# A change to a kernel

A Trainium2 kernel in raw Bass. Each change is traced through the code before it is run; then its result is given, and at the end why.

## The inputs

From the reference program:

~~~python
D_MODEL = 1024
BATCH = 1
SEQ = 256
DEPTH = 2
N_MIXERS = 2
N_SSM_LAYERS = (DEPTH + 1) // 2
N_ATTN_LAYERS = DEPTH // 2
SSM_WIDTH = D_MODEL
SSM_GROUP = 16
SSM_GROUPS = SSM_WIDTH // SSM_GROUP
SSM_STATE = 64
DT_MIN = 1e-3
DT_MAX = 1e-1
HEAD_DIM = 128
N_HEADS = D_MODEL // HEAD_DIM
ATTN_WIDTH = N_HEADS * HEAD_DIM
ROT_DIM = HEAD_DIM // 4
ROPE_THETA = 500000.0
MOBA_BLOCK = 256
MOBA_TOPK = 3
Q_CHUNK = 128
NORM_EPS = 1e-6
MLA_HEADS = 8
MLA_NOPE = 64
MLA_ROPE = 32
MLA_V = 64
MLA_Q_RANK = 256
MLA_KV_RANK = 128
Q_BLOCK = 128
CONV_CH = 512
CONV_WIDTH = 31
RET_HEADS = 4
RET_DK = 128
RET_DV = 256
RET_CHUNK = 128
FFN_HIDDEN = -(-8 * D_MODEL // (3 * 256)) * 256
N_BRANCH = 3
ROPE_BASE = 10000.0
EPS = 1e-6
IN_SPLITS = (MLA_Q_RANK, MLA_KV_RANK, MLA_ROPE, 2 * CONV_CH,
             RET_HEADS * RET_DK, RET_HEADS * RET_DK, RET_HEADS * RET_DV, RET_HEADS * RET_DV,
             N_BRANCH * D_MODEL)
_drawn_inputs = setup_inputs
def setup_inputs(seed=0):
    out = dict(first_inputs(seed))
    for name, value in second_inputs(seed + 1).items():
        if name != "x":
            out[name + "_2"] = value
    return out
def setup_inputs(seed=0):
    import zlib
    import numpy as np
    out = dict(_drawn_inputs(seed))
    spreads = {}
    factors = {'norm_g': 3.538,
     'ssm_a_re': 43.493,
     'ssm_b_glu': 8.0,
     'attn_q_gain': 8.0,
     'attn_k_gain': 8.0,
     'ln_ffn_post_2': 16.783,
     'mla_q_norm_2': 21.819,
     'mla_kv_norm_2': 8.0,
     'conv_ln_g_2': 22.512,
     'conv_ln_b_2': 23.856,
     'ret_gn_g_2': 27.552,
     'ln_mix_post_2': 8.0,
     'ln_ffn_pre_2': 3.658,
     'conv_b_dw_2': 8.0,
     'ret_decay_logits_2': 29.72}
    for name, (base, spread) in spreads.items():
        noise = np.random.default_rng([zlib.crc32(name.encode()), seed]).standard_normal(out[name].shape)
        drawn = base * np.exp(spread * noise) if base else spread * noise
        out[name] = __import__('jax').numpy.asarray(drawn.astype(out[name].dtype))
    for name, factor in factors.items():
        out[name] = (out[name] * factor).astype(out[name].dtype)
    return out
~~~

## The kernel

This version passes the check below. Parts that the changes do not touch are left out, as marked.

~~~python
import math
from contextlib import ExitStack
import numpy as np
import concourse.bass as bass
from concourse import mybir
F32 = mybir.dt.float32
F32R = mybir.dt.float32r
I32 = mybir.dt.int32
ALU = mybir.AluOpType
ACT = mybir.ActivationFunctionType
AX = mybir.AxisListType.X
P = 128
SEQ = 256
TT = SEQ // P
D = 1024
DT = D // P
# ... lines 17 to 37 left out
FCH = 256
# ... lines 39 to 82 left out
    half = dim // 2
# ... lines 84 to 86 left out
C_ID, C_MASK = 0, 128
# ... lines 88 to 96 left out
NORMS = ["hn", "h1"] + [f"L{l}.{n}" for l in range(DEPTH2) for n in ("h", "h2")]
# ... lines 98 to 126 left out
def build(nc, stream, consts, x_in, ssm_ab, ssm_ldt, ssm_bc, rows, qk_gain, positions, decay, conv_p, lat_gain, out):
# ... lines 128 to 142 left out
    with ctx:
        def sb(name, shape, dt=F32, scope=None):
            return (scope or ctx).enter_context(nc.sbuf_tensor(name, shape, dt))
        def sem(name):
            return ctx.enter_context(nc.semaphore(name))
# ... lines 148 to 170 left out
        before = [max((m for m in range(n) if place[m] == place[n]), default=None) for n in range(NS)]
# ... lines 172 to 182 left out
        ident = const[:, C_ID:C_ID + P]
        xT = sb("x_T", [P, TT, D])
        hT = sb("h_T", [P, TT, D])
# ... lines 186 to 198 left out
        f_hi = sb("act_F_hi", [P, DT, SEQ], F32R)
        f_lo = sb("act_F_lo", [P, DT, SEQ], F32R)
# ... lines 201 to 295 left out
        turned_bank = [ctx.enter_context(nc.psum_tensor(f"turned{i}", [P, 512], F32)) for i in range(2)]
        mixed_bank = [ctx.enter_context(nc.psum_tensor(f"mixed{i}", [P, 512], F32)) for i in range(2)]
# ... lines 298 to 320 left out
        turned = sem("turned_ready")
        turned_hi = sem("turned_hi_made")
        turned_lo = sem("turned_lo_made")
        mixed = sem("mixed_ready")
        dt_exp = sem("dt_exp")
# ... lines 326 to 331 stand in the diff
        decay_exp = sem("decay_exp")
        angles = sem("angles")
        sines = sem("sines")
# ... lines 335 to 404 left out
        ret_g_gained = sem("ret_g_gained")
# ... lines 406 to 414 left out
        mix_scaled = sem("mix_scaled")
# ... lines 416 to 435 left out
        mix_at, turn_at = {}, {}
        no_high = []
        def highs(n):
            return n + 1 - sum(m <= n for m in no_high)
# ... lines 440 to 450 left out
        def reader_of(name, t):
            l, kind, i = split_name(name)
            n = 2 * i + t + 1
            return {
# ... lines 455 to 464 left out
                "mla_o.": (mla_weighed, 4 * l + n), "conv_o.": (conv_weighed, 4 * l + n),
                "ret_o.": (ret_weighed, 4 * l + n),
                "out.": (mix_scaled, 4 * l + n), "down.": (ffn_scaled, 4 * l + n),
# ... lines 468 to 477 stand in the diff
        def gain_row(eng, name):
            n = gain_no[name]
            eng.wait_ge(gain_in[n % 2], 16 * (n // 2))
# ... lines 481 to 490 left out
        def bank_of(eng, name, t):
            c = table[name]
            if t == 0 and name in tiled:
                eng.wait_ge(first_tile, tiled[name])
# ... lines 495 to 503 stand in the diff
        def conv_part(b):
            return conv_F[:, 2 * b:2 * b + 2, PAD:PAD + SEQ]
        def glu_part(i, t):
# ... lines 507 to 509 left out
        def _(pe):
# ... lines 511 to 513 left out
            def whole_slot(s, par, first, last, tiles=range(TT)):
                pe.wait_ge(raw_in[place[pos]], landed(pos))
                w = s["width"]
                for t in tiles:
# ... lines 518 to 520 left out
                    for kk in range(s["nk"]):
                        k = s["k"] + kk
                        i = pe.matmul(acc[par][t][:, 0:w], f0[:, k, t * P:(t + 1) * P], whole(pos, slice(kk * w, (kk + 1) * w)),
                                      start=first and kk == 0, stop=last and kk == s["nk"] - 1)
                return i
            def wait_turned(n):
                if n > DT // 2:
                    pe.wait_ge(turned_lo, n - DT // 2)
                else:
                    pe.wait_ge(turned_hi, n)
# ... lines 531 to 597 left out
            def by_tile(n, before):
                nonlocal pos
                a = pos
                for t in range(TT):
                    for j in range(n):
                        pos = a + j if t else a
                        for step in before.get((t, j), ()):
                            step()
                        name = slots[a + j]["chunk"]
                        i = tile_slot(a + j, t)
                        if t == TT - 1:
                            i.then_inc(slot_used, 1)
                        elif name in tiled and a + j == table[name]["end"] - 1:
                            i.then_inc(first_tile, 1)
                for j in range(n):
                    name = slots[a + j]["chunk"]
                    acc_user[table[name]["par"]] = name
                pos = a + n
            def turn_tile(name, t, half, src, ready):
                n = len(turn_at)
                turn_at[f"{name}.{t}.{half}"] = (n, pos)
                if n >= 2:
                    wait_turned(n - 1)
                pe.wait_ge(*ready(t, half))
# ... lines 622 to 629 stand in the diff
                if mix_user[n % 2]:
                    pe.wait_ge(mix_user[n % 2][0], mix_user[n % 2][1])
                mix_user[n % 2] = (who, value)
                return mixed_bank[n % 2]
            def turn(name, ktiles, src, ready, feeds=False, behind=1, begin=0):
                start = len(turn_at)
# ... lines 636 to 642 left out
                for k in range(begin, ktiles, 2):
                    n = len(turn_at)
                    turn_at[f"{name}.{k // 2}"] = (n, pos)
                    if n >= 2:
                        wait_turned(n - 1)
                    for t in range(TT):
                        who, value = ready(t, k)
# ... lines 650 to 652 left out
                    i.then_inc(turned, 1)
# ... lines 654 to 657 left out
            def split_made():
                wait_turned(len(turn_at))
            def tiles_of(tensor):
                return lambda t, k: tensor[:, t, k * P:(k + 1) * P]
            pe.wait_ge(consts_in, 16)
            pe.wait_ge(col_rows_in, 32)
            pe.transpose(mixed_bank[0][:, 0:2 * DT], col_rows[:, :], const[0:2 * DT, C_ID:C_ID + 2 * DT]).then_inc(cols_turned, 1)
# ... lines 665 to 677 left out
            def taps(qd):
# ... lines 679 to 690 left out
                i.then_inc(mixed, 1)
                turned_b(qd, 0)
            def turned_b(qd, n):
# ... lines 694 to 697 left out
                i.then_inc(mixed, 1)
            def turned_taps_and_b(qd):
# ... lines 700 to 703 left out
                i.then_inc(mixed, 1)
                for n in range(1, 4):
                    turned_b(qd, n)
            def turned_u(qd):
# ... lines 708 to 711 left out
                i.then_inc(mixed, 1)
# ... lines 713 to 752 left out
            def turned_y(part):
                for t in range(TT):
                    pe.wait_ge(y_landed[part], 16 * TT)
# ... lines 756 to 760 left out
                i.then_inc(mixed, 1)
            def glu_slot(part):
                pe.wait_ge(y_lo_made, part + 1)
# ... lines 764 to 806 left out
            turned_y(3)
            glu_slot(2)
            def turner(name, src, ready):
# ... lines 810 to 824 stand in the diff
                    h, done = i - 1, base + i
                    if i < n_heads:
                        pe.wait_ge(*roped(i))
                        b = mix(f"{tag}.qk{i}", qk_copied, done + 1)
                        for n, src in enumerate((src_q, src_k)):
                            for t in range(TT):
                                x = pe.transpose(b[0:dk, (2 * n + t) * P:(2 * n + t + 1) * P], src(t, i), ident)
                        x.then_inc(mixed, 1)
                    gap()
                    if i > 0:
                        pe.wait_ge(probs_scaled, 2 * done)
                        b = mix(f"{tag}.pt{h}", probs_T_copied, done)
                        for qt in range(TT):
                            for kt in range(qt + 1 if masked else TT):
                                n = kt + qt if masked else 2 * kt + qt
                                x = pe.transpose(b[:, n * P:(n + 1) * P], probs[:, h % 2, qt, kt * P:(kt + 1) * P], ident)
                        x.then_inc(mixed, 1)
                    if i < n_heads:
                        pe.wait_ge(qk_copied, done + 1)
# ... lines 844 to 848 left out
                        x.then_inc(mixed, 1)
                    for step in ahead[0:1] if i == n_heads else ():
                        step()
                    gap()
                    for step in ahead[1:2] if i == n_heads else ():
                        step()
                    if i > 0 and (masked or h % 2):
                        pe.wait_ge(probs_T_copied, done)
# ... lines 857 to 861 left out
            def attn_product(h, probs):
                pe.wait_ge(v_copied, 2 * (h // 4) + 2)
                b = mix(f"attn.o{h}", *((outs_copied, h + 1) if h < HEADS - 2 else (attn_rows, h - HEADS // 2 + 2)))
                pt = a_pt[:, h % 2, :, :, :].rearrange("p a b c -> p (a b c)")
                pe.matmul(b[:, 0:SEQ], vT[:, 0, h * HD:(h + 1) * HD], pt[:, 0:SEQ], start=True, stop=False)
                pe.matmul(b[:, P:SEQ], vT[:, 1, h * HD:(h + 1) * HD], pt[:, SEQ:CAUSAL], start=False, stop=True).then_inc(mixed, 1)
            heads("attn", HEADS, HD, lambda t, h: qT[:, t, h * HD:(h + 1) * HD], lambda t, h: kT[:, t, h * HD:(h + 1) * HD],
# ... lines 869 to 878 stand in the diff
                split_made()
                run(12)
                pe.wait_ge(mla_roped, 2 * TT * (l + 1))
# ... lines 882 to 885 left out
                def mla_product(h, _):
                    n = len(turn_at)
                    turn_at[f"L{l}.mla.pair{h // 2}"] = (n, pos)
                    wait_turned(n - 1)
                    for kt in range(TT):
                        for e in range(2):
                            x = pe.matmul(turned_bank[n % 2][MV * e:MV * (e + 1), 0:SEQ], mv[:, kt, h - 1 + e, :],
                                          m_pt[:, e, kt, :, :].rearrange("p q k -> p (q k)"), start=(kt == 0),
                                          stop=(kt == TT - 1), skip_group_check=True)
                    x.then_inc(turned, 1)
                fillers = [36]
                def turned_ret_qk(h):
# ... lines 898 to 902 left out
                    x.then_inc(mixed, 1)
# ... lines 904 to 910 left out
                for t in range(TT):
# ... lines 912 to 917 left out
                    x.then_inc(turned, 1)
                run(2)
                pe.wait_ge(ret_v_copied, 4 * (l + 1))
                for h in range(RH + 1):
                    if h < RH:
# ... lines 923 to 927 left out
                        x.then_inc(mixed, 1)
                    if h > 0:
# ... lines 930 to 935 left out
                        x.then_inc(mixed, 1)
                wait_turned(turn_at[f"L{l}.cback1"][0] + 1)
                for n in range(2):
# ... lines 939 to 943 left out
                    x.then_inc(mixed, 1)
# ... lines 945 to 947 left out
                def turn_ro(k):
                    fed.append(len(turn_at) + 1)
                    turn(f"L{l}.ro", k + 2, tiles_of(hT), lambda t, k: (ret_rows, 4 * l + 2 * (k // 4) + t + 1), begin=k)
# ... lines 951 to 963 left out
                go, have = turner(f"L{l}.merged", lambda t, k: gates[:, 0, t, k * P:(k + 1) * P],
                                  lambda t, half: (merged, 4 * l + 2 * half + t + 1))
                by_tile(2, {(0, 1): [go(0, 0)], (1, 0): [go(1, 0)], (1, 1): [go(0, 1)]})
# ... lines 967 to 974 stand in the diff
                for kk in range(2):
                    for t in range(TT):
                        x = pe.transpose(b[:, kk * SEQ + t * P:kk * SEQ + (t + 1) * P],
                                         ffn_h[:, 0, t * FCH + kk * P:t * FCH + (kk + 1) * P], ident)
                x.then_inc(mixed, 1)
# ... lines 980 to 984 left out
                by_tile(4, {})
                if l + 1 < DEPTH2:
                    go, have = norm_turner(f"L{l + 1}.h", 4 + 2 * l)
            assert pos == NS, (pos, NS)
        @block.sync
        def _(sp):
# ... lines 991 to 1015 left out
            for s, d in enumerate(slots):
# ... lines 1017 to 1035 left out
                sp.dma_start(whole(s, slice(0, n)), src).then_inc(*loaded(s))
# ... lines 1037 to 1042 left out
        def _(act):
            pos = 0
            def make_hi(s):
# ... lines 1046 to 1051 left out
                act.activation(high(s, slice(0, n)), whole(s, slice(0, n)), ACT.Copy).then_inc(hi_made, 1)
            splits = splitter(make_hi)
            def take(name):
                n, p = mix_at[name]
                splits(p + AHEAD)
                act.wait_ge(mixed, n + 1)
# ... lines 1058 to 1064 left out
            def turn_hi(name, dst, ktiles, scale=1.0, k0=0, begin=0, ahead=AHEAD):
                for k in range(begin, ktiles, 2):
                    n, p = turn_at[f"{name}.{k // 2}"]
                    splits(p + ahead)
                    act.wait_ge(turned, n + 1)
                    nk = min(2, ktiles - k)
                    act.activation(dst[:, k0 + k:k0 + k + nk, :], turned_bank[n % 2][:, 0:nk * SEQ].rearrange("p (k t) -> p k t", t=SEQ),
                                   ACT.Copy, scale=scale).then_inc(turned_hi, 1)
            last_squares = None
            def squares(src, total, done, value, scale=1.0, out=junk):
# ... lines 1075 to 1077 left out
                act.activation(out[:, 0:src.shape[1]], src, ACT.Square, scale=scale, accum_out=total).then_inc(done, 1)
                last_squares = (done, value)
            norms_squared = Count()
            norms_squared.n = TT
            def norm_square(name, t, half, ready, value):
                act.wait_ge(ready, value)
# ... lines 1084 to 1089 stand in the diff
                act.wait_ge(turned, n + 1)
                act.activation(f_hi[:, 4 * half:4 * half + 4, t * P:(t + 1) * P],
                               turned_bank[n % 2][:, :].rearrange("p (k t) -> p k t", t=P),
                               ACT.Copy, scale=scale).then_inc(turned_hi, 1)
            def evac(name, tiles=range(TT)):
                l, kind, i = split_name(name)
                cols = slice(i * 512, (i + 1) * 512)
                odd = slice((i % 2) * 512, (i % 2 + 1) * 512)
# ... lines 1098 to 1100 left out
                for t in tiles:
                    b = bank_of(act, name, t)
                    read, value = who[t][0], who[t][1]
                    if kind == "ssm_in." and i < 2:
                        act.wait_ge(norm_roots, 1)
                        act.activation(uT[:, t, cols], b, ACT.Copy, scale=stats_of("hn", 6)[:, 2 + t:3 + t]).then_inc(read, 1)
# ... lines 1107 to 1117 left out
                    elif kind == "attn_in." and i < 6:
                        act.activation(vT[:, t, odd], b, ACT.Copy).then_inc(read, 1)
                    elif kind == "attn_in.":
                        act.activation(z_heads(i, t), b, ACT.Tanh, scale=0.5).then_inc(attn_z_tanh, 1)
                    elif kind == "lat.":
                        a = stats_of(f"L{l}.lat", 8)
                        act.activation(cT[:, t, :], b, ACT.Copy).then_inc(read, 1)
# ... lines 1125 to 1127 left out
                    elif kind == "glu." and i == 0:
                        act.activation(conv_part(t), b.rearrange("p (k t) -> p k t", t=SEQ), ACT.Copy, scale=0.5).then_inc(read, 1)
                    elif kind == "glu.":
                        act.activation(conv_t[:, t, :], b, ACT.Tanh, scale=0.5).then_inc(read, 1)
                    elif kind == "uq.":
                        act.activation(mq[:, t, 4 * i:4 * i + 4, :], b.rearrange("p (h d) -> p h d", h=4), ACT.Copy).then_inc(read, 1)
                    elif kind == "ukv.":
                        v = b.rearrange("p (h d) -> p h d", h=4)
                        act.activation(mk[:, t, 4 * i:4 * i + 4, 0:NOPE], v[:, :, 0:NOPE], ACT.Copy)
                        act.activation(mv[:, t, 4 * i:4 * i + 4, :], v[:, :, NOPE:NOPE + MV], ACT.Copy).then_inc(read, 1)
                    elif kind == "ret." and i < 4:
                        act.activation(rv[:, t, odd], b, ACT.Copy).then_inc(read, 1)
# ... lines 1140 to 1164 left out
            def gained(k):
                n = turn_at[f"hn.{k // 2}"][0]
                act.wait_ge(turned, n + 1)
# ... lines 1168 to 1170 left out
                x.then_inc(turned_hi, 1)
# ... lines 1172 to 1229 left out
            def order_u(qd):
                act.wait_ge(u_sub_in[qd % 2], 16 * (qd // 2 + 1))
                if qd > 0:
                    act.wait_ge(mixed, mix_at[f"ssm{qd - 1}.u"][0] + 1)
                act.activation(u_by_group[:, :, :, :], u_sub[:, qd % 2, :, :].rearrange("p m (g c) -> p g m c", c=GROUP), ACT.Copy).then_inc(u_ordered, 1)
            def group_u(qd):
# ... lines 1236 to 1238 left out
                act.activation(u_group_F[:, qd % 2, :, :], b[:, :].rearrange("p (g k) -> p g k", k=P), ACT.Copy).then_inc(u_groups_copied, 1)
# ... lines 1240 to 1306 left out
            tile_hi("yg", 1, 1, 0.125, 4)
# ... lines 1308 to 1313 left out
            def normed_tail(name, x_at):
# ... lines 1315 to 1320 left out
                    norm_square(name, 0, 1, x_updated, x_at + 3)
                else:
                    splits(end)
# ... lines 1324 to 1337 stand in the diff
                end = pos + table[f"L{l}.{kind}1"]["n"]
                splits(end + 3)
                evac(f"L{l}.{kind}1", [0])
                splits(end + 4)
                x_at = 8 * l + (kind == "down.") * 4
# ... lines 1343 to 1355 stand in the diff
            def heads(tag, n_heads, dk, qk, probs, probs_t, stt, base, masked, gap, extra, out, ahead=()):
                def keys(t):
                    return slice(0, P) if masked and t == 0 else slice(0, SEQ)
                def divide(h):
                    act.wait_ge(sums_inverted, base + h + 1)
                    for t in range(TT):
                        act.activation(probs[:, h % 2, t, keys(t)], probs[:, h % 2, t, keys(t)], ACT.Copy,
                                       scale=stt[:, h % 2, 4 + t:5 + t]).then_inc(probs_scaled, 1)
                for i in range(n_heads + 1):
                    if i < n_heads:
                        b = take(f"{tag}.qk{i}")
                        act.activation(qk[0:dk, i % 2, :], b[0:dk, :], ACT.Copy).then_inc(qk_copied, 1)
# ... lines 1368 to 1373 left out
                    if i > 0:
                        b = take(f"{tag}.pt{i - 1}")
                        n = CAUSAL if masked else TT * SEQ
                        act.activation(probs_t[:, (i - 1) % 2, :, :, :].rearrange("p a b c -> p (a b c)")[:, 0:n], b[:, 0:n],
                                       ACT.Copy).then_inc(probs_T_copied, 1)
# ... lines 1379 to 1397 left out
            def attn_hi_of(a, n, gated):
                act.wait_ge(attn_rows, gated)
                act.activation(f_hi[:, a:a + n, :], gF[:, a:a + n, :], ACT.Copy, scale=0.5).then_inc(attn_hi, 1)
            def attn_gap(i, half):
                run(1)
            def attn_out(h):
                if h < HEADS - 2:
# ... lines 1405 to 1408 left out
                    act.activation(gF[:, h, :], b[:, 0:SEQ], ACT.Copy).then_inc(outs_copied, 1)
# ... lines 1410 to 1419 left out
            for l in range(DEPTH2):
# ... lines 1421 to 1441 left out
                def mla_out(h):
                    if h % 2:
                        n, p = turn_at[f"L{l}.mla.pair{h // 2}"]
                        splits(p + AHEAD)
                        act.wait_ge(turned, n + 1)
                        act.activation(mo_hi[:, h // 2, :], turned_bank[n % 2][:, 0:SEQ], ACT.Copy).then_inc(turned_hi, 1)
# ... lines 1448 to 1462 left out
                for h in range(RH):
                    b = take(f"L{l}.ro{h}")
                    o = (rqT, rkT)[h // 2][:, :, (h % 2) * RDV:(h % 2 + 1) * RDV]
                    act.activation(o, b[:, :].rearrange("p (t e) -> p t e", t=TT), ACT.Copy).then_inc(ret_o_copied, 1)
# ... lines 1467 to 1484 left out
                act.activation(cf_hi[:, :, :].rearrange("p k t -> p (k t)"), flat, ACT.Copy, scale=0.5).then_inc(conv_hi, 1)
# ... lines 1486 to 1491 left out
                for c in range(HT // 2 + 1):
                    if c < HT // 2:
                        run(4)
                    if c == 1:
                        act.activation(h2_hi[:, 0:2, :].rearrange("p k t -> p (k t)"), take(f"L{l}.f0")[:, :],
                                       ACT.Copy, scale=0.5).then_inc(hid_hi, 1)
                    elif c > 1:
                        act.wait_ge(ffn_hid, FFN_F * l + c - 1)
                        act.activation(h2_hi[:, 2 * c - 2:2 * c, :].rearrange("p k t -> p (k t)"), ffn_h[:, (c - 1) % 2, :],
                                       ACT.Copy, scale=0.5).then_inc(hid_hi, 1)
# ... lines 1502 to 1507 left out
        def _(dve):
            count = Count()
            pos = 0
            def make_lo(s):
# ... lines 1512 to 1515 left out
                dve.tensor_tensor(low(s, slice(0, n)), whole(s, slice(0, n)), high(s, slice(0, n)).bitcast(F32),
                                  ALU.subtract).then_inc(lo_made, 1)
            splits = splitter(make_lo)
            def take(name):
                n, p = mix_at[name]
                splits(p + AHEAD)
                dve.wait_ge(mixed, n + 1)
# ... lines 1523 to 1529 left out
            def turn_lo(name, hi, lo, ktiles, scale=1.0, k0=0, begin=0, ahead=AHEAD):
                for k in range(begin, ktiles, 2):
                    n, p = turn_at[f"{name}.{k // 2}"]
                    splits(p + ahead)
                    dve.wait_ge(turned_hi, highs(n))
                    nk = min(2, ktiles - k)
                    dve.scalar_tensor_tensor(out=lo[:, k0 + k:k0 + k + nk, :].rearrange("p k t -> p (k t)"),
                                             in0=turned_bank[n % 2][:, 0:nk * SEQ], scalar=scale,
                                             in1=hi[:, k0 + k:k0 + k + nk, :].rearrange("p k t -> p (k t)").bitcast(F32),
                                             op0=ALU.mult, op1=ALU.subtract).then_inc(turned_lo, 1)
            def stt(o, a, s, b, op0=ALU.mult, op1=ALU.mult):
                return dve.scalar_tensor_tensor(out=o, in0=a, scalar=s, in1=b, op0=op0, op1=op1)
            def tt(o, a, b, op):
                return dve.tensor_tensor(o, a, b, op)
            def ts(o, a, s1_, s2_, op0, op1=None):
                return dve.tensor_scalar(o, a, s1_, s2_, op0, op1) if op1 else dve.tensor_scalar(o, a, s1_, s2_, op0)
            def cmul(o_r, o_i, a_r, a_i, b_r, b_i, w):
# ... lines 1547 to 1551 left out
                tt(o_r, w[0], w[1], ALU.subtract).then_inc(dve_steps, count())
                tt(o_i, w[2], w[3], ALU.add).then_inc(dve_steps, count())
                dve.wait_ge(dve_steps, count.n)
            def apply_norm(no, gain, t):
# ... lines 1556 to 1563 stand in the diff
                dve.wait_ge(turned_hi, highs(n))
                part = (slice(None), slice(4 * half, 4 * half + 4), slice(t * P, (t + 1) * P))
                stt(f_lo[part], turned_bank[n % 2][:, :].rearrange("p (k t) -> p k t", t=P), scale,
                    f_hi[part].bitcast(F32), ALU.mult, ALU.subtract).then_inc(turned_lo, 1)
            def evac(name, tiles=range(TT)):
                l, kind, i = split_name(name)
                cols = slice(i * 512, (i + 1) * 512)
                odd = slice((i % 2) * 512, (i % 2 + 1) * 512)
# ... lines 1572 to 1590 left out
                for t in tiles:
# ... lines 1592 to 1620 left out
                    elif kind in ("out.", "down."):
                        dve.wait_ge(post_sums, 8 * l + (kind == "down.") * 4 + 2 * i + t + 1)
                        g = gain_row(dve, f"L{l}.mix_post" if kind == "out." else f"L{l}.ffn_post")
                        tt(hT[:, t, cols], b, g[:, cols], ALU.mult).then_inc(read, 1)
                    elif kind == "ffn." and i == 0:
                        part = slice(t * FCH, (t + 1) * FCH)
                        dve.wait_ge(ffn0_tanh, TT * l + t + 1)
                        stt(ffn_t[:, 0, part], ffn_t[:, 0, part], 1.0, b[:, 0:FCH], ALU.add).then_inc(dve_steps, count())
                        dve.wait_ge(dve_steps, count.n)
                        tt(ffn_h[:, 0, part], ffn_t[:, 0, part], b[:, FCH:2 * FCH], ALU.mult).then_inc(read, 1)
# ... lines 1631 to 1641 left out
            def reduced(ang, turns_w, both):
                n = ang.shape[1]
                for c, quarter in enumerate((0.25, 0.0)):
                    ts(turns_w[:, c * n:(c + 1) * n], ang, 1.0 / TWO_PI, quarter, ALU.mult, ALU.add).then_inc(dve_steps, count())
                dve.wait_ge(dve_steps, count.n)
                ts(turns_w, turns_w, ROUND, ROUND, ALU.add, ALU.subtract).then_inc(dve_steps, count())
# ... lines 1648 to 1836 left out
            def y_lo(part):
                b = mixed_bank[mix_at[f"y{part}"][0] % 2]
                dve.wait_ge(y_hi_made, part + 1)
                two = slice(2 * part, 2 * part + 2)
                stt(f_lo[:, two, :].rearrange("p k t -> p (k t)"), b[:, :], 0.5,
                    f_hi[:, two, :].rearrange("p k t -> p (k t)").bitcast(F32), ALU.mult, ALU.subtract).then_inc(y_lo_made, 1)
# ... lines 1843 to 1874 left out
            def y_gated(part):
                dve.wait_ge(y_landed[part], 16 * TT)
                dve.wait_ge(y_hi_made, part + 1)
# ... lines 1878 to 1891 left out
            def glu_bias(i, t):
                tt(glu_part(i, t), bank_of(dve, f"glu.{i}", t), gain_row(dve, "b_glu")[:, halves[i]], ALU.add).then_inc(glu_biased, 1)
            def glu_gate(i, t):
                dve.wait_ge(glu_tanh, 2 * t + i + 1)
                stt(yT[:, t, halves[i]], glu_part(i, t), 1.0, yT[:, t, halves[i]], ALU.add).then_inc(glu_rows, 1)
# ... lines 1897 to 1904 left out
            tile_lo("yg", 0, 1, 0.125, 2)
# ... lines 1906 to 1908 left out
            tile_lo("yg", 1, 0, 0.125, 3)
            glu_gate(1, 1)
            tile_lo("yg", 1, 1, 0.125, 4)
# ... lines 1912 to 1916 left out
            def normed_tail(name, last, gain):
                nonlocal pos
                no, end = NORMS.index(name), pos + 4
                splits(end)
                for chunk in last:
# ... lines 1922 to 1935 stand in the diff
                dve.wait_ge(mix_scaled if kind == "out." else ffn_scaled, 4 * l + 3 + t)
                dve.wait_ge(post_roots, 4 * l + (kind == "down.") * 2 + t + 1)
                for e in halves:
                    stt(xT[:, t, e], hT[:, t, e], a[:, 6 + t:7 + t], xT[:, t, e], ALU.mult, ALU.add).then_inc(x_normed, 1)
            def post_normed_tail(name, l, kind, gain):
# ... lines 1941 to 1945 left out
                residual(l, kind, 0)
                splits(end + 4)
                if name:
# ... lines 1949 to 1965 stand in the diff
                for t in range(TT):
                    dve.wait_ge(squares_made, 2 * e + t + 1)
                    dve.tensor_reduce(a[:, 4 * t:4 * t + 4], sq[:, t, :].rearrange("p (h d) -> p h d", d=HD), AX, ALU.add).then_inc(squares_summed, 1)
            def qk_rows(i):
                part = slice((i % 2) * 512, (i % 2 + 1) * 512)
                return [(qT, kT)[i // 2][:, t, part].rearrange("p (h d) -> p h d", d=HD) for t in range(TT)]
# ... lines 1972 to 1980 left out
            def qk_rope(i):
# ... lines 1982 to 1995 left out
                for t in range(TT):
                    tt(v[t][:, :, 0:half], w[t][0], w[t][1], ALU.subtract).then_inc(dve_steps, count())
# ... lines 1998 to 2025 left out
            def attn_lo_of(a, n, made):
                dve.wait_ge(attn_hi, made)
                flat = [x[:, a:a + n, :].rearrange("p h q -> p (h q)") for x in (f_lo, gF, f_hi)]
                stt(flat[0], flat[1], 0.5, flat[2].bitcast(F32), ALU.mult, ALU.subtract).then_inc(attn_lo, 1)
            def gate_pair(k):
                dve.wait_ge(outs_copied, 2 * k + 2)
                dve.wait_ge(attn_z_silu, k + 1)
                part = gF[:, 2 * k:2 * k + 2, :].rearrange("p h q -> p (h q)")
                tt(part, part, szF[:, 2 * k:2 * k + 2, :].rearrange("p h q -> p (h q)"), ALU.mult).then_inc(attn_rows, 1)
# ... lines 2035 to 2133 left out
            for l in range(DEPTH2):
# ... lines 2135 to 2246 left out
                for c in range(HT // 2 + 1):
                    if c < HT // 2:
                        run(4)
                    if c > 0:
                        dve.wait_ge(hid_hi, HT // 2 * l + c)
                        hid = ffn_h[:, (c - 1) % 2, :] if c > 1 else mixed_bank[mix_at[f"L{l}.f0"][0] % 2][:, :]
                        stt(h2_lo[:, 2 * c - 2:2 * c, :].rearrange("p k t -> p (k t)"), hid, 0.5,
                            h2_hi[:, 2 * c - 2:2 * c, :].rearrange("p k t -> p (k t)").bitcast(F32), ALU.mult,
                            ALU.subtract).then_inc(hid_lo, 1)
# ... lines 2256 to 2258 left out
        def _(pool):
            count = Count()
            def tt(o, a, b, op):
                return pool.tensor_tensor(o, a, b, op)
            def load_gain(n):
                if n >= 4:
                    pool.wait_ge(GAINS[n - 2][1], GAINS[n - 2][2])
                pool.dma_start(gains[:, n % 2, :], rows[n, :].partition_broadcast(P)).then_inc(gain_in[n % 2], 16)
            def roots(o, sums, size, done):
# ... lines 2268 to 2270 left out
                tt(o, o, minus_half[:, 0:width], ALU.pow).then_inc(done, 1)
            def root_of_sums(a, t, done):
# ... lines 2273 to 2275 left out
                tt(a[:, 6 + t:7 + t], a[:, 4 + t:5 + t], minus_half[:, 0:1], ALU.pow).then_inc(done, 1)
            def root_of_norm(no, t, sums):
                pool.wait_ge(norm_sums, TT + 4 * (no - 1) + sums)
# ... lines 2279 to 2288 left out
            def squared_turn(o, x, done=None):
# ... lines 2290 to 2292 left out
                tt(o[:, 0, :], v[:, 2, :], v[:, 3, :], ALU.subtract).then_inc(pool_steps, count())
                pool.wait_ge(pool_steps, count.n)
                last = pool.tensor_scalar(o[:, 1, :], par[:, 14, :], 2.0, None, ALU.mult)
                if done:
                    last.then_inc(done, 1)
# ... lines 2298 to 2307 left out
            while 4 * n < NSUB:
# ... lines 2309 to 2313 left out
                tt(turn[:, 0, :, n:2 * n], w0[:, 0], w1[:, 1], ALU.subtract).then_inc(pool_steps, count())
                tt(turn[:, 1, :, n:2 * n], w1[:, 0], w0[:, 1], ALU.add).then_inc(pool_steps, count())
                pool.wait_ge(pool_steps, count.n)
                if n == 2:
                    a = stats_of("hn", 6)
                    pool.wait_ge(norm_sums, TT)
                    roots(a[:, 2:4], a[:, 0:2], D, norm_roots)
# ... lines 2321 to 2328 left out
            pool.dma_start(lgw[:, 5, :], decay.partition_broadcast(P)).then_inc(qk_gain_in, 16)
            load_gain(2)
            load_gain(3)
# ... lines 2332 to 2338 stand in the diff
                pool.wait_ge(squares_summed, 2 * n + 2)
                a = stats_of(f"qk{i}", 16)
                roots(a[:, 8:16], a[:, 0:8], HD, qk_roots)
            load_gain(5)
            for l in range(DEPTH2):
# ... lines 2344 to 2358 left out
                tt(ret_g[:, :, :], ret_g[:, :, :], g.unsqueeze(1).broadcast_to([P, TT, D]), ALU.mult).then_inc(ret_g_gained, 1)
# ... lines 2360 to 2374 left out
                for kind in ("out.", "down."):
                    a = stats_of(f"L{l}.{kind}post", 8)
                    no = 2 * l + (kind == "down.")
                    for t in range(TT):
                        pool.wait_ge(post_sums, 4 * no + 3 + t)
# ... lines 2380 to 2462 left out
~~~

## The check

Each version is built for the chip and then run in the instruction-level simulator with its race detector on. The run must end, and the outputs must be finite and agree with the reference within bounds. A version can fail by a data race, a semaphore race, a deadlock, NaN or inf, wrong values, a read of memory that it has not written, or a refusal by the build. The simulator fills memory that was never written with NaN and refuses most reads of bytes that still belong to an earlier tile. The race detector takes semaphore waits and drains, with what follows from them, as order. Queue order serves between TensorE's matmuls and transposes, except in the row-tile case below; on another engine it does not order a compute instruction's write after an earlier compute instruction's read, whatever the distance. It also counts as data races, when nothing orders them, two engines on one PSUM bank and 32-partition quadrant, reads included; two matmuls from different row tiles of one tiling mode into one bank and quadrant; and two Pool instructions in which different Q7 cores both read or both write the same 16 partitions, the cores being counted from each operand's start partition. A wait on an engine's compute instruction covers its earlier compute instructions. Most reads of SBUF or PSUM bytes last written under another tensor's name are refused, padding included.

## Change 1, to the kernel above

~~~diff
--- before.py
+++ after.py
@@ -326,6 +326,8 @@
         norm_sums = sem("norm_sums")
         norm_roots = sem("norm_roots")
         rows_normed = sem("rows_normed")
+        late_hi = sem("late_quarters_hi")
+        late_lo = sem("late_quarters_lo")
         ssm_rates = sem("ssm_rates")
         ssm_mag = sem("ssm_mag")
         decay_abs = sem("decay_abs")
@@ -468,10 +470,10 @@
                 "ffn.": (ffn0_hid, TT * l + t + 1) if i == 0 else (ffn_gated if t == 0 else ffn_hid, FFN_F * l + i),
             }[kind]
         GAINS = [("norm0", None, 0), ("d_skip", None, 0), ("b_glu", glu_biased, 4),
-                 ("norm1", rows_normed, 4)]
+                 ("norm1", rows_normed, 8)]
         for l in range(DEPTH2):
-            GAINS += [(f"L{l}.mix_pre", rows_normed, 8 + 8 * l), (f"L{l}.gn", ret_g_gained, l + 1),
-                      (f"L{l}.mix_post", mix_scaled, 4 * l + 4), (f"L{l}.ffn_pre", rows_normed, 12 + 8 * l),
+            GAINS += [(f"L{l}.mix_pre", rows_normed, 16 + 16 * l), (f"L{l}.gn", ret_g_gained, l + 1),
+                      (f"L{l}.mix_post", mix_scaled, 4 * l + 4), (f"L{l}.ffn_pre", rows_normed, 24 + 16 * l),
                       (f"L{l}.ffn_post", ffn_scaled, 4 * l + 4)]
         gain_no = {g[0]: n for n, g in enumerate(GAINS)}
         gain_in = [sem(f"gain_in{i}") for i in range(2)]
@@ -495,9 +497,12 @@
             else:
                 eng.wait_ge(slot_used, c["end"])
             return acc[c["par"]][t][:, 0:c["width"]]
-        def normed(no, t, half):
-            return 4 * (no - 1) + 2 * t + half + 1
+        def normed(no, t, quarter):
+            return 8 * (no - 1) + 4 * t + quarter + 1
         halves = [slice(h * (D // 2), (h + 1) * (D // 2)) for h in range(2)]
+        quarters = [slice(q * (D // 4), (q + 1) * (D // 4)) for q in range(4)]
+        def late_quarter(name, t, q):
+            return 4 * (NORMS.index(name) - 1) + 2 * t + q - 1
         def z_heads(i, t):
             a = 4 * (i - 6) + 2 * t
             return szF[:, a:a + 2, :].rearrange("p h q -> p (h q)")
@@ -622,8 +627,25 @@
                 for kk in range(4):
                     i = pe.transpose(turned_bank[n % 2][:, kk * P:(kk + 1) * P], src(t, 4 * half + kk), ident)
                 i.then_inc(turned, 1)
+            def turn_quarter(name, t, q, ready):
+                if q < 2:
+                    n = len(turn_at)
+                    turn_at[f"{name}.{t}.{q}"] = (n, pos)
+                    wait_turned(n - 1)
+                    b, done = turned_bank[n % 2], turned
+                else:
+                    b, done = mix(f"{name}.{t}.{q}", late_lo, late_quarter(name, t, q)), mixed
+                pe.wait_ge(*ready(t, q))
+                for kk in range(2):
+                    i = pe.transpose(b[:, kk * P:(kk + 1) * P], hT[:, t, (2 * q + kk) * P:(2 * q + kk + 1) * P], ident)
+                i.then_inc(done, 1)
             def tile_ready(name, t, half):
                 wait_turned(turn_at[f"{name}.{t}.{half}"][0] + 1)
+            def quarter_ready(name, t, q):
+                if q < 2:
+                    tile_ready(name, t, q)
+                else:
+                    pe.wait_ge(late_lo, late_quarter(name, t, q))
             def mix(name, who, value):
                 n = len(mix_at)
                 mix_at[name] = (n, pos)
@@ -810,15 +832,19 @@
                 return (lambda t, half: lambda: turn_tile(name, t, half, src, ready),
                         lambda t, half: lambda: tile_ready(name, t, half))
             def norm_turner(name, no):
-                return turner(name, tiles_of(hT), lambda t, half: (rows_normed, normed(no, t, half)))
+                ready = lambda t, q: (rows_normed, normed(no, t, q))
+                return (lambda t: [lambda q=q: turn_quarter(name, t, q, ready) for q in range(4)],
+                        lambda t, q: lambda: quarter_ready(name, t, q))
             go, have = turner("yg", tiles_of(yT), lambda t, half: (glu_rows, 2 * t + half + 1))
             by_tile(2, {(0, 0): [lambda: pe.wait_ge(y_lo_made, PARTS)], (1, 1): [go(0, 0)]})
             by_tile(4, {(0, 0): [go(0, 1), have(0, 0)], (0, 1): [go(1, 0)], (0, 2): [have(0, 1)],
                         (1, 0): [have(1, 0), go(1, 1)], (1, 2): [have(1, 1)]})
+            def quarters_had(go, have, begin):
+                return {(0, 0): begin + [have(0, 0)], (0, 1): [have(0, 1)], (0, 2): [have(0, 2)], (0, 3): [have(0, 3)] + go(1),
+                        (1, 0): [have(1, 0)], (1, 1): [have(1, 1)], (1, 2): [have(1, 2)], (1, 3): [have(1, 3)]}
             go, have = norm_turner("h1", 1)
-            by_tile(4, {(1, 3): [go(0, 0), go(0, 1)]})
-            by_tile(4, {(0, 0): [have(0, 0)], (0, 2): [have(0, 1)], (0, 3): [go(1, 0), go(1, 1)],
-                        (1, 0): [have(1, 0)], (1, 2): [have(1, 1)]})
+            by_tile(4, {(1, 3): go(0)})
+            by_tile(4, quarters_had(go, have, []))
             run(ATTN_AHEAD - 4)
             def heads(tag, n_heads, dk, src_q, src_k, qk, probs, probs_t, base, masked, roped, gap, product, ahead=()):
                 for i in range(n_heads + 1):
@@ -869,10 +895,9 @@
                   a_qk, a_p, a_pt, 0, True, lambda h: (attn_qk_roped, 4 * (h // 4) + 4), attn_gap, attn_product)
             go, have = norm_turner("L0.h", 2)
             by_tile(4, {(0, 0): [lambda: pe.wait_ge(attn_lo, HEADS // 2 - 1)], (0, 2): [lambda: pe.wait_ge(attn_lo, HEADS // 2 + 1)],
-                        (1, 3): [go(0, 0), go(0, 1)]})
+                        (1, 3): go(0)})
             for l in range(DEPTH2):
-                by_tile(4, {(0, 0): [go(0, 0), go(0, 1), have(0, 0)] if l else [have(0, 0)], (0, 2): [have(0, 1)],
-                            (0, 3): [go(1, 0), go(1, 1)], (1, 0): [have(1, 0)], (1, 2): [have(1, 1)]})
+                by_tile(4, quarters_had(go, have, go(0) if l else []))
                 run(7)
                 turn(f"L{l}.lat", 3, tiles_of(cnT), lambda t, k: (lat_rows, 2 * l + t + 1))
                 run(1)
@@ -967,8 +992,7 @@
                 by_tile(4, {(0, 0): [have(0, 0)], (0, 2): [have(0, 1), go(1, 1)], (1, 0): [have(1, 0)], (1, 2): [have(1, 1)]})
                 by_tile(4, {})
                 go, have = norm_turner(f"L{l}.h2", 3 + 2 * l)
-                by_tile(4, {(0, 0): [go(0, 0), go(0, 1), have(0, 0)], (0, 2): [have(0, 1)],
-                            (0, 3): [go(1, 0), go(1, 1)], (1, 0): [have(1, 0)], (1, 2): [have(1, 1)]})
+                by_tile(4, quarters_had(go, have, go(0)))
                 run(4)
                 pe.wait_ge(ffn0_hid, TT * (l + 1))
                 b = mix(f"L{l}.f0", hid_lo, HT // 2 * l + 1)
@@ -1084,6 +1108,13 @@
                 norms_squared()
                 a = stats_of(name, 8)
                 squares(xT[:, t, halves[half]], a[:, 2 * t + half:2 * t + half + 1], norm_sums, norms_squared.n, D ** -0.5)
+            def quarter_hi(name, t, q, ahead):
+                n, p = (turn_at if q < 2 else mix_at)[f"{name}.{t}.{q}"]
+                splits(p + ahead)
+                act.wait_ge(turned if q < 2 else mixed, n + 1)
+                b = (turned_bank if q < 2 else mixed_bank)[n % 2]
+                act.activation(f_hi[:, 2 * q:2 * q + 2, t * P:(t + 1) * P], b[:, 0:2 * P].rearrange("p (k t) -> p k t", t=P),
+                               ACT.Copy).then_inc(turned_hi if q < 2 else late_hi, 1)
             def tile_hi(name, t, half, scale=1.0, ahead=AHEAD):
                 n, p = turn_at[f"{name}.{t}.{half}"]
                 splits(p + ahead)
@@ -1324,14 +1355,14 @@
                     for half in range(2):
                         norm_square(name, 0, half, x_updated, x_at + half + 1)
                 splits(end + 2)
-                for half in range(2):
-                    tile_hi(name, 0, half, ahead=3)
+                for q in range(4):
+                    quarter_hi(name, 0, q, ahead=3)
                 splits(end + 3)
                 if name != "h1":
                     norm_square(name, 1, 0, x_updated, x_at + 3)
                 norm_square(name, 1, 1, x_updated, x_at + 4)
-                for half in range(2):
-                    tile_hi(name, 1, half, ahead=4)
+                for q in range(4):
+                    quarter_hi(name, 1, q, ahead=4)
                 pos = end
             def post_normed_tail(name, l, kind, no):
                 nonlocal pos
@@ -1343,13 +1374,13 @@
                 for half in range(2):
                     norm_square(name, 0, half, x_normed, x_at + half + 1)
                 evac(f"L{l}.{kind}1", [1])
-                for half in range(2):
-                    tile_hi(name, 0, half, ahead=2)
+                for q in range(4):
+                    quarter_hi(name, 0, q, ahead=2)
                 for half in range(2):
                     norm_square(name, 1, half, x_normed, x_at + half + 3)
                 splits(end + 5)
-                for half in range(2):
-                    tile_hi(name, 1, half, ahead=4)
+                for q in range(4):
+                    quarter_hi(name, 1, q, ahead=4)
                 pos = end
             normed_tail("h1", 0)
             run(ATTN_AHEAD)
@@ -1556,8 +1587,19 @@
                 g = gain_row(dve, gain)
                 a = stats_of(NORMS[no], 8)
                 dve.wait_ge(norm_roots, 2 * no + t + 1)
-                for e in halves:
+                for e in quarters:
                     stt(hT[:, t, e], xT[:, t, e], a[:, 6 + t:7 + t], g[:, e]).then_inc(rows_normed, 1)
+            def quarter_lo(name, t, q, ahead):
+                n, p = (turn_at if q < 2 else mix_at)[f"{name}.{t}.{q}"]
+                splits(p + ahead)
+                if q < 2:
+                    dve.wait_ge(turned_hi, highs(n))
+                else:
+                    dve.wait_ge(late_hi, late_quarter(name, t, q))
+                b = (turned_bank if q < 2 else mixed_bank)[n % 2]
+                part = (slice(None), slice(2 * q, 2 * q + 2), slice(t * P, (t + 1) * P))
+                tt(f_lo[part], b[:, 0:2 * P].rearrange("p (k t) -> p k t", t=P), f_hi[part].bitcast(F32),
+                   ALU.subtract).then_inc(turned_lo if q < 2 else late_lo, 1)
             def tile_lo(name, t, half, scale=1.0, ahead=AHEAD):
                 n, p = turn_at[f"{name}.{t}.{half}"]
                 splits(p + ahead)
@@ -1922,14 +1964,16 @@
                     evac(chunk, [0])
                 splits(end + 1)
                 apply_norm(no, gain, 0)
-                for half in range(2):
-                    tile_lo(name, 0, half, ahead=3)
+                for q in range(2):
+                    quarter_lo(name, 0, q, ahead=3)
                 for chunk in last:
                     evac(chunk, [1])
+                for q in range(2, 4):
+                    quarter_lo(name, 0, q, ahead=3)
                 splits(end + 3)
                 apply_norm(no, gain, 1)
-                for half in range(2):
-                    tile_lo(name, 1, half, ahead=4)
+                for q in range(4):
+                    quarter_lo(name, 1, q, ahead=4)
                 pos = end
             def residual(l, kind, t):
                 a = stats_of(f"L{l}.{kind}post", 8)
@@ -1949,17 +1993,18 @@
                     no = NORMS.index(name)
                     dve.wait_ge(x_normed, 8 * l + (kind == "down.") * 4 + 2)
                     apply_norm(no, gain, 0)
+                    for q in range(2):
+                        quarter_lo(name, 0, q, ahead=2)
                 evac(last, [1])
-                if name:
-                    for half in range(2):
-                        tile_lo(name, 0, half, ahead=2)
                 residual(l, kind, 1)
                 if name:
+                    for q in range(2, 4):
+                        quarter_lo(name, 0, q, ahead=2)
                     dve.wait_ge(x_normed, 8 * l + (kind == "down.") * 4 + 4)
                     apply_norm(no, gain, 1)
                     splits(end + 5)
-                    for half in range(2):
-                        tile_lo(name, 1, half, ahead=4)
+                    for q in range(4):
+                        quarter_lo(name, 1, q, ahead=4)
                 pos = end
             def qk_sums(i):
                 a, e = stats_of(f"qk{i}", 16), QK_NO[i]
@@ -2332,7 +2377,7 @@
             load_gain(4)
             for t in range(TT):
                 root_of_norm(1, t, 3 + t)
-            pool.wait_ge(rows_normed, 4)
+            pool.wait_ge(rows_normed, 8)
             for n in range(2):
                 pool.dma_start(qkg[:, n, :], qk_gain[n, :].partition_broadcast(P)).then_inc(qk_gain_in, 16)
             for i, n in QK_NO.items():
~~~

### Trace

1. Hunks in order.
- New semaphores `late_hi`, `late_lo`.
- `GAINS` thresholds on `rows_normed` doubled.
- `normed` counts 8 per norm; new `quarters`, `late_quarter`.
- PE: `turn_quarter` (q<2 into `turned_bank`, q>=2 into `mixed_bank` through `mix`), `quarter_ready`.
- PE: `norm_turner` gives four turns per tile; `quarters_had` is used for h1, L*.h, L*.h2.
- ACT: `quarter_hi` writes `f_hi`, replacing `tile_hi` in both tails.
- DVE: `apply_norm` writes `hT` in quarters; `quarter_lo` writes `f_lo`; order changed in both tails.
- Pool: `rows_normed` wait 4 becomes 8.

2. Counts. `apply_norm` increments `rows_normed` 4 times per tile, 8 per norm. NORMS: h1=1, L0.h=2, L0.h2=3, L1.h=4, L1.h2=5. `normed(1,0,0)=1`, `normed(1,1,3)=8`, `normed(5,1,3)=40`. `GAINS`: norm1 8, L0.mix_pre 16, L0.ffn_pre 24, L1.mix_pre 32, L1.ffn_pre 40, each the end of its norm. `late_quarter`: h1 gives 1, 2 (t=0), 3, 4 (t=1); L0.h gives 5 to 8; L1.h2 ends at 20. ACT and DVE each increment in the order t0q2, t0q3, t1q2, t1q3, which matches. `turn_at` still gains two entries per tile, so `highs(n)` and the `turned` numbering are unchanged. `mixed` gains four per norm, and readers take their number from `mix_at`.

3. Shapes and operands. Quarter q covers `hT` columns 256q to 256q+255, which are k-tiles 2q, 2q+1; the transposes fill bank columns 0:256. `f_hi[:, 2q:2q+2, tP:(t+1)P]` is [128,2,128], as is the rearranged bank. The `tt` in `quarter_lo` has one PSUM input and one SBUF input; the Trainium skill, "PSUM — Partial Sum Buffer", allows VectorE one tensor input from PSUM. The old scale for these norms was the default 1.0, so subtraction alone gives the same value. No SBUF or PSUM is added.

4. Do weight slots wait for the right quarter? The old table had `have(0,0)` (k 0 to 3) before slot 0 and `have(0,1)` before slot 2, so slot j holds k-tiles 2j, 2j+1, which is quarter j. `have(t,j)` now stands before slot j. For q<2 it calls `wait_turned(n+1)`; with n+1 above 4 that is a wait on `turned_lo` at n+1-4, as for the old halves. For q>=2 it waits `late_lo`, which follows `late_hi` through DVE's wait. Both `f_hi` and `f_lo` are covered. The body of `tile_slot` is left out.

5. Mixed bank reuse. For h1, t0q2 takes `mix` number n, t0q3 n+1, t1q2 n+2. `mix` waits on the previous user of the bank, then records `(late_lo, value)`. t1q2 waits `late_lo>=1`, t1q3 `late_lo>=2`; the next attention `mix` waits 3, then 4. On the bank, ACT reads after `mixed>=n+1` and DVE reads after `late_hi`, so no two engines meet there. `y_lo` reads a mixed bank, and PE passes `y_lo_made>=PARTS` before h1. That closes the bank side.

6. Is `hT` rewritten before PE has transposed it? In `post_normed_tail` with a name, DVE now issues: `apply_norm(0)` (writes `hT[:,0,:]`), lo(0,q0), lo(0,q1), `evac(last,[1])` (writes `hT[:,1,512:1024]`), `residual(1)` (reads `hT[:,1]`), lo(0,q2), lo(0,q3), wait `x_normed>=...+4`, `apply_norm(1)`. Tile 1's evac touches tile 1 only. The rewrite of `hT[:,1]` follows the `x_normed` wait on `residual(1)`. Later writers of `hT` come after matmuls that PE issues behind the transposes and behind `late_lo`. Ordered by those waits.

7. Does moving lo(0,q0..1) before `evac(last,[1])` form a cycle? Take L0.h2. ACT order: squares of tile 0, `evac(kind1,[1])`, hi(0,q0..3), squares of tile 1 (need `x_normed` +3, +4), hi(1,·). lo(0,q0) needs ACT hi(0,q0), which sits behind ACT's `evac(kind1,[1])`. That evac needs `slot_used` from the previous `by_tile(4, {})`, which PE finishes before `go(0)`. DVE's evac waits `post_sums` from ACT, and the ACT branch for "out." is left out; from the printed direction ACT comes first and DVE second, so ACT does not wait on DVE's evac of that tile. PE `go(0)`: `wait_turned(n-1)` on older turns, `rows_normed` 17 to 20 from `apply_norm(0)`, and older mixed users. None depend on later DVE work.

8. `residual(1)` now precedes lo(0,q2..3). It waits `post_roots` for tile 1 from Pool, which waits `post_sums>=4*no+4`, given by ACT's evac above. Pool's lines between (presumably `root_of_norm`) are left out; its tile-0 root needs only ACT's tile-0 squares. ACT's hi(0,q2) needs only PE. Then PE slots (0,2), (0,3) get `late_lo` 9, 10, and `go(1)` waits `rows_normed` 21 to 24 from `apply_norm(1)`, which needs ACT's tile-1 squares, behind hi(0,q3) and `residual(1)`, both done. The chain runs forward.

9. `splits` look-ahead. Tile 0 turns in post tails have p=a (first slot of the group), ahead 2. On DVE they follow `splits(end + 4)`, where the old `tile_lo` with the same p+2 also followed, so nothing new is split. Tile 1 turns stand at (0,3) with pos=a, ahead 4, the same p as the old halves. In `normed_tail`, go(0) is at (1,3), p=end-1, ahead 3, reaching end+2 as before; q2, q3 after the evac ask the same value. The `splitter` body is left out, but no printed argument grows.

10. `normed_tail` on DVE: apply_norm(0), lo(0,q0..1), evac tile 1, lo(0,q2..3). The evac of tile 1 needs `slot_used` from slot (1,3), which PE issues after all four turns of go(0). Do q2, q3 need anything behind that evac? They need `rows_normed` 3, 4 for h1 and 11, 12 for L0.h (already given) and the previous mixed users. For h1 those are y parts, finished. For L0.h they are the last attention outputs, `attn_rows` at h-2, produced on DVE in the attention stage before `normed_tail`. ACT: hi(0,q0..3) needs only PE, then the tile-1 squares wait `x_updated` +4 (for L0.h +3 too) from DVE's evac, which on DVE waits behind lo(0,q1) only. No loop closes.

11. `f_hi`/`f_lo` write after PE reads. In `normed_tail` go(0) is issued before slot (1,3), and ACT writes tile 0 columns of `f_hi` while that slot reads tile 1 columns `P:2P`; the bytes are disjoint. Earlier tile 0 matmuls precede the transposes on PE, and the wait on `turned` or `mixed` covers earlier PE instructions. Tile 1 writes follow `go(1)`, issued after all of the earlier group. In the attention case `f_lo` tile 0 was last written by `attn_lo_of` and PE waited `attn_lo` before the transposes.

12. Semaphore races. `late_hi` is incremented by ACT alone, `late_lo` by DVE alone, `mixed` and `turned` by PE alone. `load_gain` waits use the doubled thresholds from step 2, and the Pool wait of 8 marks the end of h1, as 4 did.

13. Weighing. No fault followed from the printed lines. The riskiest new access is the PE transpose into `mixed_bank` for q>=2, closed by the `mix_user` wait in `mix` with `(late_lo, late_quarter(...))`. Next is the reordered DVE tail, where a cycle through left-out lines would show as a deadlock. The version is forecast to pass.

Verdict before the run: it passes the check (chance of passing: 77 in 100).

### Result

The version passed the check. It also gave the right result on a Trainium2 chip.

## Why change 1 passed

A near version failed with a data race:

~~~text
PsumBankConflict: PSUM bank conflict (core 0): PE WRITE(turned0) and the earlier Activation READ(turned0) both use PSUM bank 4, partitions 0-31, and nothing orders them: the earlier instruction is Activation instruction #131 and engine PE is only synchronized with Activation instructions through #129.
Prior Instruction I-9210 : ACT Activation wait:S[turned_ready]>=9 out=[dt.float32r@act_F_hi_set:[[2048, 128], [256, 2], [1, 128]]] in=[dt.float32@turned0_set:[[512, 128], [1, 256]], 0, 1, 0] func=ActivationFunctionType.Copy  update:S[turned_hi_made]++1
[cut]
~~~

From that version to this one (the hunks that bear on the fault; one other is left out):

~~~diff
--- before.py
+++ after.py
@@ -327,4 +327,6 @@
         norm_roots = sem("norm_roots")
         rows_normed = sem("rows_normed")
+        late_hi = sem("late_quarters_hi")
+        late_lo = sem("late_quarters_lo")
         ssm_rates = sem("ssm_rates")
         ssm_mag = sem("ssm_mag")
@@ -500,6 +502,6 @@
         halves = [slice(h * (D // 2), (h + 1) * (D // 2)) for h in range(2)]
         quarters = [slice(q * (D // 4), (q + 1) * (D // 4)) for q in range(4)]
-        def quarter_of_bank(n, q):
-            return turned_bank[n % 2][:, (q // 2) * 2 * P:(q // 2 + 1) * 2 * P]
+        def late_quarter(name, t, q):
+            return 4 * (NORMS.index(name) - 1) + 2 * t + q - 1
         def z_heads(i, t):
             a = 4 * (i - 6) + 2 * t
@@ -627,15 +629,22 @@
                 i.then_inc(turned, 1)
             def turn_quarter(name, t, q, ready):
-                n = len(turn_at)
-                turn_at[f"{name}.{t}.{q}"] = (n, pos)
                 if q < 2:
+                    n = len(turn_at)
+                    turn_at[f"{name}.{t}.{q}"] = (n, pos)
                     wait_turned(n - 1)
+                    b, done = turned_bank[n % 2], turned
+                else:
+                    b, done = mix(f"{name}.{t}.{q}", late_lo, late_quarter(name, t, q)), mixed
                 pe.wait_ge(*ready(t, q))
-                b = quarter_of_bank(n, q)
                 for kk in range(2):
                     i = pe.transpose(b[:, kk * P:(kk + 1) * P], hT[:, t, (2 * q + kk) * P:(2 * q + kk + 1) * P], ident)
-                i.then_inc(turned, 1)
-            def tile_ready(name, t, part):
-                wait_turned(turn_at[f"{name}.{t}.{part}"][0] + 1)
+                i.then_inc(done, 1)
+            def tile_ready(name, t, half):
+                wait_turned(turn_at[f"{name}.{t}.{half}"][0] + 1)
+            def quarter_ready(name, t, q):
+                if q < 2:
+                    tile_ready(name, t, q)
+                else:
+                    pe.wait_ge(late_lo, late_quarter(name, t, q))
             def mix(name, who, value):
                 n = len(mix_at)
@@ -1101,9 +1110,10 @@
                 squares(xT[:, t, halves[half]], a[:, 2 * t + half:2 * t + half + 1], norm_sums, norms_squared.n, D ** -0.5)
             def quarter_hi(name, t, q, ahead):
-                n, p = turn_at[f"{name}.{t}.{q}"]
+                n, p = (turn_at if q < 2 else mix_at)[f"{name}.{t}.{q}"]
                 splits(p + ahead)
-                act.wait_ge(turned, n + 1)
-                act.activation(f_hi[:, 2 * q:2 * q + 2, t * P:(t + 1) * P], quarter_of_bank(n, q).rearrange("p (k t) -> p k t", t=P),
-                               ACT.Copy).then_inc(turned_hi, 1)
+                act.wait_ge(turned if q < 2 else mixed, n + 1)
+                b = (turned_bank if q < 2 else mixed_bank)[n % 2]
+                act.activation(f_hi[:, 2 * q:2 * q + 2, t * P:(t + 1) * P], b[:, 0:2 * P].rearrange("p (k t) -> p k t", t=P),
+                               ACT.Copy).then_inc(turned_hi if q < 2 else late_hi, 1)
             def tile_hi(name, t, half, scale=1.0, ahead=AHEAD):
                 n, p = turn_at[f"{name}.{t}.{half}"]
@@ -1581,10 +1591,14 @@
                     stt(hT[:, t, e], xT[:, t, e], a[:, 6 + t:7 + t], g[:, e]).then_inc(rows_normed, 1)
             def quarter_lo(name, t, q, ahead):
-                n, p = turn_at[f"{name}.{t}.{q}"]
+                n, p = (turn_at if q < 2 else mix_at)[f"{name}.{t}.{q}"]
                 splits(p + ahead)
-                dve.wait_ge(turned_hi, highs(n))
+                if q < 2:
+                    dve.wait_ge(turned_hi, highs(n))
+                else:
+                    dve.wait_ge(late_hi, late_quarter(name, t, q))
+                b = (turned_bank if q < 2 else mixed_bank)[n % 2]
                 part = (slice(None), slice(2 * q, 2 * q + 2), slice(t * P, (t + 1) * P))
-                tt(f_lo[part], quarter_of_bank(n, q).rearrange("p (k t) -> p k t", t=P), f_hi[part].bitcast(F32),
-                   ALU.subtract).then_inc(turned_lo, 1)
+                tt(f_lo[part], b[:, 0:2 * P].rearrange("p (k t) -> p k t", t=P), f_hi[part].bitcast(F32),
+                   ALU.subtract).then_inc(turned_lo if q < 2 else late_lo, 1)
             def tile_lo(name, t, half, scale=1.0, ahead=AHEAD):
                 n, p = turn_at[f"{name}.{t}.{half}"]
~~~

The tightest place is the PSUM target of quarters 2 and 3. The deciding rule is in the Trainium skill, "PSUM — Partial Sum Buffer": two engines on one bank and quadrant collide even at disjoint columns. The message agrees.

In the near version all four quarters used `turned_bank[n % 2]`, with `quarter_of_bank` sending q=2 and q=3 to columns 256:512, and `wait_turned(n - 1)` stood under `if q < 2:`. So the q=2 transposes waited only on `rows_normed` and wrote the bank of q=0 while its copy could still run. The message names ACT's side: I-9210 waits `turned_ready>=9`, so n=8, and reads 256 columns of `turned0` into `act_F_hi`. The PE instruction's own line is cut, but the next PE write of `turned0` after n=8 is the q=2 transpose, n=10. `turn_tile` is protected by `wait_turned(n - 1)` on every turn from n=2 on.

This version sends q>=2 through `mix(f"{name}.{t}.{q}", late_lo, late_quarter(name, t, q))`. `mix` waits on the bank's previous user and records `late_lo` as the next release. DVE raises `late_lo` after `dve.wait_ge(late_hi, ...)`, so both readers are done before PE writes again. In `turn_quarter` the turned banks are now written only after `wait_turned(n - 1)`. The version also ran correctly on the chip.

The trace in hindsight. Step 5 decided it: the `mix_user` wait on `late_lo` 1, then 2, with DVE behind `late_hi`; step 2 covered the counts and the turned numbering, and step 7 names the `wait_turned(n - 1)` that guards the turned banks. Step 10 is wrong in one detail: by the printed lines of `heads` and `attn_product`, the two mixed users before L0.h are `attn.pt7`, released by `probs_T_copied`, and `attn.o7`, released by `attn_rows` at 5, so they are not both attention outputs. ACT copies `attn.pt7` within the attention stage, so the conclusion of step 10 stands. Several steps rested on left-out lines: step 4 (`tile_slot`, the slot-to-quarter mapping inferred from the old table), step 5 (who the y parts record as mixed-bank user), step 7 (ACT's "out." branch), step 8 (Pool's lines, "presumably `root_of_norm`"), step 9 (`splitter`) and step 10 (where DVE raises `attn_rows`). The pass settles the doubt about a deadlock in the reordered DVE tails and, since no race was reported, confirms the mapping.

To carry over. When a transpose into PSUM is split into more, smaller pieces, check for each piece which bank it lands in and which wait orders it after every ScalarE and VectorE reader of that bank; other columns of the same bank and quadrant give no protection.
